# A change to a kernel

A Trainium2 kernel in raw Bass. Each change is traced through the code before it is run; then its result is given, and at the end why.

## The inputs

From the reference program:

~~~python
D_MODEL = 1024
BATCH = 1
SEQ = 128
DEPTH = 2
DEC_BATCH = 1
DEC_SEQ = 256
PAST_LEN = 128
GRID_W = 64
N_EVEN = (DEPTH + 1) // 2
N_ODD = DEPTH // 2
N_MOD = 6
EPS = 1e-6
SSD_HEADDIM = 64
SSD_HEADS = D_MODEL // SSD_HEADDIM
D_SSD = SSD_HEADS * SSD_HEADDIM
SSD_GROUPS = 4
SSD_STATE = 128
SSD_CHUNK = 128
CONV_W = 5
CONV_CH = D_SSD + 2 * SSD_GROUPS * SSD_STATE
D_SGU = D_MODEL
SGU_GROUPS = 4
SGU_GDIM = D_SGU // SGU_GROUPS
SGU_CHUNK = 128
IN_COLS = D_SSD + CONV_CH + 2 * SSD_HEADS + 2 * D_SGU
MLA_HEADS = 8
Q_RANK = 384
KV_RANK = 256
QK_NOPE = 128
QK_ROPE = 64
V_HEAD = 128
QK_DIM = QK_NOPE + QK_ROPE
ROPE_AXIS = QK_ROPE // 2
ROPE_THETA = 10000.0
Q_BLOCK = 128
D_FF = 2816
N_EXPERTS = 8
TOP_K = 2
MOE_BLOCK = 128
kernel_name = 'hybrid_ssd_sgu_mla_dit_step'
~~~

The reference program's inputs, by name, type and shape:

~~~text
x_prompt: float32 [1, 128, 1024]
x_sample: float32 [1, 256, 1024]
c: float32 [1, 1024]
state_ssm: float32 [1, 1, 2, 16, 64, 128]
cache_ckv: float32 [1, 1, 128, 256]
cache_kpe: float32 [1, 1, 128, 64]
c_ctx: float32 [1024]
w_mod: float32 [2, 1024, 6144]
b_mod: float32 [2, 6144]
w_in: float32 [1, 1024, 5152]
conv_w: float32 [1, 5, 2048]
conv_b: float32 [1, 2048]
dt_bias: float32 [1, 2, 16]
a_log: float32 [1, 2, 16]
d_skip: float32 [1, 16]
ssd_norm: float32 [1, 1024]
sgu_norm: float32 [1, 1024]
w_sp: float32 [1, 4, 128, 128]
b_sp: float32 [1, 4, 128]
w_out: float32 [1, 2048, 1024]
ffn_w_gate: float32 [1, 1024, 2816]
ffn_w_up: float32 [1, 1024, 2816]
ffn_w_down: float32 [1, 2816, 1024]
w_dq: float32 [1, 1024, 384]
q_a_norm: float32 [1, 384]
w_uq: float32 [1, 384, 1536]
w_dkv: float32 [1, 1024, 320]
kv_a_norm: float32 [1, 256]
w_ukv: float32 [1, 256, 2048]
q_norm: float32 [1, 192]
k_norm: float32 [1, 192]
w_o: float32 [1, 1024, 1024]
router: float32 [1, 1024, 8]
moe_w_gate: float32 [1, 8, 1024, 2816]
moe_w_up: float32 [1, 8, 1024, 2816]
moe_w_down: float32 [1, 8, 2816, 1024]
~~~

## The kernel

This version passes the check below. Parts that the changes do not touch are left out, as marked.

~~~python
from contextlib import ExitStack
import numpy as np
import concourse.bass as bass
from concourse import mybir
F32 = mybir.dt.float32
I32 = mybir.dt.int32
U32 = mybir.dt.uint32
ACT = mybir.ActivationFunctionType
ALU = mybir.AluOpType
AXX = mybir.AxisListType.X
P = 128
D = 1024
KT = D // P
NT = 3
TOK = NT * P
# ... lines 16 to 27 left out
MH, QR, KVR, NOPE, ROPE, VH = 8, 384, 256, 128, 64, 128
QK = NOPE + ROPE
KTILES = 4
# ... lines 31 to 45 left out
ROWS = 2 * TOK
# ... lines 47 to 54 left out
def constants():
# ... lines 56 to 59 left out
    inv = (np.float32(10000.0) ** (-np.arange(0, ROPE // 2, 2, dtype=np.float32) / np.float32(ROPE // 2))).astype(np.float32)
# ... lines 61 to 72 left out
def hybrid_trunk(nc, x_prompt, x_sample, c, state_ssm, cache_ckv, cache_kpe, c_ctx, w_mod, b_mod,
# ... lines 74 to 78 left out
    with ctx:
# ... lines 80 to 85 left out
        HTXN = sb("HTXN", [P, 2 * KT * TOK])
        HT = HTXN[:, 0:KT * TOK].rearrange("p (k t) -> p k t", k=KT)
        XN = HTXN[:, KT * TOK:].rearrange("p (t d) -> p t d", t=NT)
# ... lines 89 to 91 left out
        beyond, before = CST[:, 4 * P:5 * P], CST[:, 5 * P:6 * P]
# ... lines 93 to 113 left out
        mrow = arena[:, keep_at:keep_at + 1024].rearrange("p (b n) -> p b n", b=2)
# ... lines 115 to 117 left out
        dt_lanes = GB[:, 0, 0:TOK]
        rows = arena[:, keep_at + 1792:keep_at + 1792 + 80 + 2 * QK + KVR]
        dtb_r, alog_r, dsk_r = rows[:, 0:32], rows[:, 32:64], rows[:, 64:80]
        qn_r, kn_r, kvn_r = rows[:, 80:80 + QK], rows[:, 80 + QK:80 + 2 * QK], rows[:, 80 + 2 * QK:]
# ... lines 122 to 139 left out
        steps_of = [sgn_r, mrow.rearrange("p b n -> p (b n)")]
# ... lines 141 to 146 left out
        YT = cv_a[:, 0:2 * KT * TOK].rearrange("p (k t) -> p k t", k=2 * KT)
        aT_a, sg_a, tmp_a = lay([FT * TOK, 2 * TOK, 1024])
# ... lines 149 to 151 left out
        (v4_a, kt_a, kp_a, qt_a, qp_a, kq_a, ckvT_a, ckv_a, kpe_a, qaT_a) = lay(
            [KTILES * D, MH * 512, 4 * 512, MH * TOK, 4 * TOK, 2 * MH * QK, 2 * 512, KTILES * KVR, KTILES * ROPE, 3 * TOK])
        VV = v4_a.rearrange("p (k n) -> p k n", k=KTILES)
        kTn = kt_a.rearrange("p (h t) -> p h t", h=MH)
        kTr = kp_a.rearrange("p (h t) -> p h t", h=4)
        qTn = qt_a.rearrange("p (h t) -> p h t", h=MH)
        qTr = qp_a.rearrange("p (h t) -> p h t", h=4)
        kq_v = kq_a.rearrange("p (b n) -> p b n", b=2)
        KQN = kq_v[:, :, 0:D].rearrange("p b (h n) -> p b h n", h=MH)
        KQR = kq_v[:, :, D:].rearrange("p b (h n) -> p b h n", h=MH)
        ckvT = ckvT_a.rearrange("p (k t) -> p k t", k=2)
        ckv = ckv_a.rearrange("p (k n) -> p k n", k=KTILES)
        kpe = kpe_a.rearrange("p (k n) -> p k n", k=KTILES)
        qaT = qaT_a.rearrange("p (k t) -> p k t", k=3)
# ... lines 166 to 174 stand in the diff
        H2 = XN
        lg_lanes = act_a[:, 0:TOK]
        xe = HTXN[:, 0:NPIECE * KT * P].rearrange("p (i k t) -> p i k t", i=NPIECE, k=KT)
        xrow = XN
        early_y = XN
# ... lines 180 to 228 left out
        nmx, psum_ = stat[:, 200:224], stat[:, 224:248]
# ... lines 230 to 242 left out
        sq_done, ms_ready, rt_ready = sems("sq_done", "ms_ready", "rt_ready")
# ... lines 244 to 250 left out
        qa_ready, ckv_ready, kq_ready, kpe_ready = sems("qa_ready", "ckv_ready", "kq_ready", "kpe_ready")
        mx_ready, pr_ready = sems("mx_ready", "pr_ready")
# ... lines 253 to 260 left out
        MOD_ORDER = [0, 2, 1, 3]
# ... lines 262 to 273 left out
        def ff_chunks(label, wg, wu, wd):
            for j, (f0, n) in enumerate(GU):
# ... lines 276 to 305 left out
        for j, (n0, w_) in enumerate(WO_COLS):
            chunk(("wo", j), (0, kmaj(w_o[0])[:, :, n0:n0 + w_]))
        assert len(chunks) % RING == 0 and sum(w_ for _, w_ in WO_COLS) == D
# ... lines 309 to 312 left out
        def filled(label):
            b, n = place[label]
            return bank_full[b], n
        def drained(label):
            b, n = place[label]
            return bank_free[b], n
# ... lines 319 to 324 left out
        for n, label in enumerate(MOE_FILLS):
# ... lines 326 to 342 left out
        PER = len(MOE_CHUNKS)
        assert PER % MRING == 0
        def moe_landed(label, e):
            n = MOE_CHUNKS.index(label)
            return mslot_full[n % MRING], 16 * (e * (PER // MRING) + n // MRING + 1)
# ... lines 348 to 355 stand in the diff
                 + [("kq", i) for i in range(1, 7)] + [("n", 3)])
        def root_at(label):
            n = ROOTS.index(label)
            return n + 1, stat[:, 8 * n:8 * n + 8]
        const_dram = nc.inline_tensor(consts_np, name="tables").ap()
        iota_dram = nc.inline_tensor(np.tile(np.arange(TOK, dtype=np.float32), (P, 1)), name="slot_numbers").ap()
        x_rows = nc.dram_tensor("expert_rows", [ROWS, D], F32, kind="Internal").ap()
        y_rows = nc.dram_tensor("expert_out", [ROWS, D], F32, kind="Internal").ap()
# ... lines 364 to 367 left out
        def _(pe):
            mm, tp = nc.tensor.matmul, nc.tensor.transpose
            def fill(label, bank=None):
                if bank is None and turn[0] % BANKS == held_bank[0]:
                    turn[0] += 1
                b = turn[0] % BANKS if bank is None else bank
                turn[0] += bank is None
                fills[b] += 1
                place[label] = (b, fills[b])
                if fills[b] > 1:
                    pe.wait_ge(bank_free[b], fills[b] - 1)
                return PSUM[b], bank_full[b]
# ... lines 380 to 387 left out
            def blocks(label, sources):
                bank, full = fill(label)
                for k, src in enumerate(sources):
                    last = tp(bank[:, k * P:(k + 1) * P], src, ident)
                last.then_inc(full, 1)
# ... lines 393 to 395 left out
            bank, full = fill("col")
            tp(bank[:, 0:112], praw[0:112, 0, :], ident[0:112, 0:112])
            tp(bank[:, 112:223], praw[0:111, 1, :], ident[0:111, 0:111]).then_inc(full, 1)
            def to_feature_major(n):
                for t in range(NT):
                    pe.wait_ge(xn_ready, NT * n + t + 1)
                    for half in range(2):
                        blocks(("nt", n, t, half), [XN[:, t, (4 * half + k) * P:(4 * half + k + 1) * P] for k in range(4)])
# ... lines 404 to 407 left out
            def mod_rows(layer, j, at=None):
# ... lines 409 to 411 left out
                bank, full = fill(("mr", layer, j), at)
# ... lines 413 to 417 left out
            def mod_columns(layer, j, at=None):
                pe.wait_ge(*drained(("mr", layer, j)))
                bank, full = fill(("mc", layer, j), at)
                side = MOD_ORDER.index(j) % 2
                for m in range(4):
                    last = mm(bank[:, 2 * m:2 * m + 2], mrow[:, side, m * P:(m + 1) * P], pick[:, 0:2], start=True, stop=True)
                last.then_inc(full, 1)
            def mod_grouped(layer, j):
                label, group = ("mod", layer, j), MOD_GROUP[layer]
                n = group.index(j)
                landed(label)
                w = part(label, KT, 512)
                if n == 0:
                    pe.wait_ge(svz_ready, 1)
                    bank, full = fill(("mr", layer, "group"))
# ... lines 433 to 444 left out
            def mod_group_columns(layer):
                pe.wait_ge(*drained(("mr", layer, "group")))
                bank, full = fill(("mc", layer, "group"))
                n = 2 * len(MOD_GROUP[layer])
                for m in range(4):
                    last = mm(bank[:, 32 * m:32 * m + n], mrow[:, 0, m * P:(m + 1) * P], pick[:, 0:n], start=True, stop=True)
                last.then_inc(full, 1)
            def gate_rows(layer, which, n, sides=(0, 1)):
                pe.wait_ge(mod_ready, layer + 2)
                for s in sides:
                    for half in range(2):
                        bank, full = fill(("gb", n, s, half))
# ... lines 457 to 460 left out
            def token_major(name, label, lhs, kt, width):
                landed(label)
                w = part(label, kt, width)
                for t in range(NT):
                    bank, full = fill((name, t))
# ... lines 466 to 470 left out
            def first_rows(half):
                for t in range(NT):
                    pe.wait_ge(xn_ready, t + 1)
                    blocks(("nt", 0, t, half), [XN[:, t, (4 * half + k) * P:(4 * half + k + 1) * P] for k in range(4)])
# ... lines 475 to 483 left out
            begun = [fill(("xbc", m, "p")) for m in range(4)]
            spare = turn[0] % BANKS
            turn[0] += 1
            def begin(m):
                for k in range(4):
                    mm(begun[m][0][:, 0:TOK], w[:, k, m * P:(m + 1) * P], HT[:, k, :], start=(k == 0), stop=False)
# ... lines 490 to 498 left out
            for j in range(4):
# ... lines 500 to 504 left out
                for m in range(4):
                    bank, full = begun[m] if j == 0 else fill(("xbc", 4 * j + m, "p"))
                    for k in range(4 if j == 0 else 0, KT):
                        last = mm(bank[:, 0:TOK], w[:, k, m * P:(m + 1) * P], HT[:, k, :], start=(k == 0), stop=(k == KT - 1))
# ... lines 509 to 512 left out
                if j == 0:
                    pe.wait_ge(wsp_loaded, 16)
                    blocks("wsp", [praw[:, 2 + g, :] for g in range(SGRP)])
            pe.wait_ge(small_loaded, 16 * 15)
            bank, full = fill("dt_lanes")
            for k in range(KT):
                q = 32 * (k % 4)
                last = mm(bank[q:q + 32, 0:TOK], wdt[:, k, :], HT[:, k, :], start=(k < 4), stop=(k >= 4))
# ... lines 521 to 523 left out
            bank, full = fill("dt")
# ... lines 525 to 533 left out
            for t in range(NT):
                pe.wait_ge(vn_ready, t + 1)
                for half in range(2):
                    bank, full = fill(("sg", t, half))
# ... lines 538 to 542 left out
            for t in range(NT):
                for q in range(3):
                    blocks(("xs", t, q), [CV[:, 4 * q + k, TOK0[t]:TOK0[t] + P] for k in range(4)])
            pe.wait_ge(dta_ready, 1)
            bank, full = fill("cs")
# ... lines 548 to 553 left out
            for t in range(NT):
                bank, full = fill(("cb", t))
# ... lines 556 to 559 left out
            for d in range(2):
                for half in range(2):
                    blocks(("st", d, half), [st_raw[:, d, 4 * half + k, :] for k in range(4)])
            def z_tile(j, t):
                if t == 0:
                    landed(("z", j))
                w = part(("z", j), KT, 512)
                bank, full = fill((("z", j, "p"), t))
                for k in range(KT):
                    last = mm(bank[:, :], HT[:, k, t * P:(t + 1) * P], w[:, k, :], start=(k == 0), stop=(k == KT - 1))
                last.then_inc(full, 1)
                released[("z", j)] = filled((("z", j, "p"), t))
            for t in range(NT):
                z_tile(0, t)
            for d in range(2):
                pe.wait_ge(xde_ready, d + 1)
                for half in range(2):
                    bank, full = fill(("cst", d, half))
# ... lines 578 to 581 left out
            def state_output(t, d):
                for half in range(2):
                    bank, full = fill(("off", t, d, half))
# ... lines 585 to 593 left out
            z_tile(1, 0)
            for d in range(2):
                pe.wait_ge(xde_ready, 3 + d)
                for half in range(2):
                    bank, full = fill(("own", d, half))
                    for g in range(2):
                        gg = 2 * half + g
                        last = mm(bank[:, g * 256:(g + 1) * 256], BT[:, 1 + d, gg * P:(gg + 1) * P], W[:, d, gg * 256:(gg + 1) * 256], start=True, stop=True)
                    last.then_inc(full, 1)
            z_tile(1, 1)
            def decays(i):
                bank, full = fill(("sc", i))
                pe.wait_ge(r_ready, i + 1)
# ... lines 607 to 617 stand in the diff
                if g % 2 == 0:
                    bank, full = fill(("y", t, g // 2))
                pe.wait_ge(wm_ready, i + 1)
                for h in range(HPG):
                    hh = HPG * g + h
# ... lines 623 to 631 left out
            for t in range(NT):
                for half in range(2):
                    blocks(("yu", t, half), [U[:, t, (4 * half + k) * P:(4 * half + k + 1) * P] for k in range(4)])
# ... lines 635 to 637 left out
            for t in range(2):
                for half in range(2):
                    pe.wait_ge(*drained(("yu", t, half)))
                bank, full = fill((("wout", 0, "p"), t))
# ... lines 642 to 644 left out
            for t in range(NT):
                pe.wait_ge(yn_ready, t + 1)
                for half in range(2):
                    blocks(("yy", t, half), [Y[:, t, (4 * half + k) * P:(4 * half + k + 1) * P] for k in range(4)])
# ... lines 649 to 658 left out
            bank, full = fill((("wout", 0, "p"), 2))
# ... lines 660 to 668 left out
            for j, (f0, n) in enumerate(GU):
                label = ("ffn", "gu", j)
                landed(label)
                for m in range(n):
                    for name, at in (("g", 0), ("u", 2048)):
                        w = part(label, KT, n * P, at)
                        bank, full = fill((name, f0 + m))
                        for k in range(KT):
                            last = mm(bank[:, 0:TOK], w[:, k, m * P:(m + 1) * P], HT[:, k, :], start=(k == 0), stop=(k == KT - 1))
# ... lines 678 to 683 left out
            for dp in range(4):
                banks = [fill(("down", dp, t)) for t in range(NT)]
                for fh in range(2):
# ... lines 687 to 689 left out
                    for t in range(NT):
                        for f in range(FH):
                            last = mm(banks[t][0][:, 0:256], aT[:, FH * fh + f, t * P:(t + 1) * P], w[:, f, :],
                                      start=(fh == 0 and f == 0), stop=(fh == 1 and f == FH - 1))
                        if fh == 1:
                            last.then_inc(banks[t][1], 1)
# ... lines 696 to 702 left out
            def turn_ckv(t):
                blocks(("ckvT", t), [ckv[:, t, k * P:(k + 1) * P] for k in range(2)])
            turn_ckv(3)
            def expand(i):
                kind, t = TILES[i]
                if kind == "k":
# ... lines 709 to 712 left out
                    for j in range(4):
                        bank, full = fill(("kv", t, j))
# ... lines 715 to 718 left out
                else:
                    pe.wait_ge(*drained(("qaT", t)))
                    for j in range(4):
# ... lines 722 to 724 left out
                        bank, full = fill(("q", t, j))
# ... lines 726 to 731 left out
            token_major("dkv_p", "dkv", HT, KT, KVR + ROPE)
# ... lines 733 to 736 left out
            for t in range(NT):
                pe.wait_ge(qa_ready, t + 1)
                blocks(("qaT", t), [qa[:, t, k * P:(k + 1) * P] for k in range(3)])
            for i in range(len(TILES)):
                if i + 1 < len(TILES):
                    expand(i + 1)
                pe.wait_ge(kq_ready, i + 1)
                for q in range(2):
                    blocks(("hT", i, q), [KQN[:, i % 2, 4 * q + k, :] for k in range(4)])
                blocks(("hT", i, 2), [kq_v[:, i % 2, D + k * P:D + (k + 1) * P] for k in range(4)])
# ... lines 747 to 778 stand in the diff
            for j, (_, w_) in enumerate(WO_COLS):
                token_major(("wo", j, "p"), ("wo", j), OT, KT, w_)
            gate_rows(1, 5, 3, (0,))
            to_feature_major(3)
            ht_ready(3)
            bank, full = fill("lg_lanes")
            for k in range(KT):
                q = 32 * (k % 4)
                last = mm(bank[q:q + 8, 0:TOK], wrt[:, k, :], HT[:, k, :], start=(k < 4), stop=(k >= 4))
            last.then_inc(full, 1)
            def rows_again(t):
                for half in range(2):
                    blocks(("h2", t, half), [HT[:, 4 * half + k, t * P:(t + 1) * P] for k in range(4)])
            rows_again(0)
            pe.wait_ge(*drained("lg_lanes"))
            bank, full = fill("lg")
# ... lines 795 to 799 left out
            bank, full = fill("rank")
# ... lines 801 to 811 left out
            for q in range(2):
                bank, full = fill(("ga0", q))
# ... lines 814 to 855 left out
            def hidden(e, pieces, kind, j, i):
                bank, full = moe_fill((kind, j, i), e)
# ... lines 858 to 868 left out
                if i > 0 and (kind, j) == ("g", 0):
                    for q in range(2):
                        pe.wait_ge(*moe_drained(("X", i, q), e))
                for k in range(KT):
                    if i == 0 and k % 4 == 0:
                        pe.wait_ge(*moe_landed((kind, j, k // 4), e))
                    wt = moe_part((kind, j, k // 4), 4)[:, k % 4, :]
# ... lines 876 to 885 left out
            def hidden_rest(e, pieces):
                for i in range(NPIECE):
# ... lines 888 to 899 left out
                    for at, kind in ((0, "g"), (256, "u")):
                        if i == 0:
                            pe.wait_ge(*moe_landed((kind, HC, 0), e))
                        wt = moe_part((kind, HC, 0), KT)
# ... lines 904 to 909 left out
                        if kind == "g" and i == len(pieces) - 1:
# ... lines 911 to 967 left out
            def output(e, pieces):
                banks = {}
                for q in range(NDN):
# ... lines 971 to 980 left out
                    for i in (range(len(pieces)) if q == 0 else reversed(range(len(pieces)))):
                        w = pieces[i][1]
                        if q == 0:
                            for h in range(halves(w)):
                                banks[i, h] = moe_fill(("y", i, h), e)
                        for f in (2 * q, 2 * q + 1):
                            if f % 4 == 0:
                                pe.wait_ge(*moe_drained(("T", f // 4, i) if f // 4 < HC else ("T5", i // 2), e))
                            if w == 96:
                                last = output_96(banks[i, 0], banks[i, 1], act_of(f, i, w), wt[:, f % 2, :], f)
                                continue
                            for h in range(2):
                                out = banks[i, h][0][0:w, :] if w > 64 else banks[i, 0][0][h * w:(h + 1) * w, :]
# ... lines 994 to 996 left out
                                if f == FT - 1 and w > 64:
                                    last.then_inc(banks[i, h][1], 1)
                            if f == FT - 1 and w == 64:
                                last.then_inc(banks[i, 0][1], 1)
# ... lines 1001 to 1060 left out
        def _(act):
            act_fn = nc.scalar.activation
            squares = [0]
            def copy(out, in_):
                return act_fn(out, in_, ACT.Copy)
            def square_sum(label, col, src, junk_):
                if label[0] != "n":
                    act.wait_ge(sq_done, squares[0])
                squares[0] += 1
                sq_at[label] = squares[0]
                act_fn(junk_, src, ACT.Square, accum_out=root_at(label)[1][:, col:col + 1]).then_inc(sq_done, 1)
            def root(label, n):
                i, cols = root_at(label)
                act.wait_ge(ms_ready, i)
                act_fn(cols[:, 0:n], cols[:, 0:n], ACT.Sqrt).then_inc(rt_ready, 1)
# ... lines 1076 to 1080 left out
            def bank_of(label):
                return PSUM[place[label][0]]
            def mod_row(layer, j):
                n = MOD_ORDER.index(j)
                if n >= 2:
                    act.wait_ge(*filled(("mc", layer, MOD_ORDER[n - 2])))
                evacuate(("mr", layer, j), [(mrow[:, n % 2, :], bank_of(("mr", layer, j))[:, :])])
            def mod_group(layer):
                if layer == 0:
                    act.wait_ge(*filled(("mc", 0, MOD_ORDER[2])))
                evacuate(("mr", layer, "group"), [(mrow[:, 0, :], bank_of(("mr", layer, "group"))[:, :])])
# ... lines 1092 to 1096 left out
            def modulated(n, layer, i, tiles=range(NT), half=0):
                for t in tiles:
# ... lines 1099 to 1101 left out
                    for k in range(4 * half, 4 * half + 4):
                        last = act_fn(HT[:, k, t * P:(t + 1) * P], bank_of(label)[:, (k % 4) * P:(k % 4 + 1) * P], ACT.Identity,
                                      bias=modT[:, layer, i * KT + k, s:s + 1], scale=modT[:, layer, (i + 1) * KT + k, s:s + 1])
# ... lines 1105 to 1119 left out
            act_fn(sv[:, :, :].rearrange("p s k -> p (s k)"), colT[:, 0, 0:16], ACT.Silu).then_inc(sv_ready, 1)
# ... lines 1121 to 1126 left out
            root(("n", 0), NT)
# ... lines 1128 to 1137 left out
            for col, norm in enumerate((k_norm, q_norm)):
                act.dma_start(gcol[:, col:col + 1], norm[0, 0:NOPE].rearrange("(p o) -> p o", o=1)).then_inc(small_loaded, 16)
                for half in range(2):
                    act.dma_start(gcol[64 * half:64 * half + 64, 2 + col:3 + col],
                                  norm[0, NOPE:].rearrange("(p o) -> p o", o=1)).then_inc(small_loaded, 16)
            act.dma_start(wdt[:, :, :], win[:, :, 3072:3104]).then_inc(small_loaded, 16)
            act.dma_start(wrt[:, :, :], kmaj(router[0])).then_inc(small_loaded, 16)
            def conv_silu(ct):
                act.wait_ge(conv_done, ct + 1)
                act_fn(CV[:, ct, :], CV[:, ct, :], ACT.Silu).then_inc(cv_ready, 1)
            act.wait_ge(raw_zero, 1)
            for ct in range(CCT):
# ... lines 1150 to 1152 left out
                evacuate(("xbc", ct, "p"), [(raw[:, ct % 4, PAD:PAD + P], b[:, 0:P]),
                                            (raw[:, ct % 4, 2 * PAD + P:2 * PAD + P + LAT], b[:, P:TOK])])
# ... lines 1155 to 1158 left out
            evacuate("dt_lanes", [(dt_lanes, bank_of("dt_lanes")[:, 0:TOK])])
# ... lines 1160 to 1162 left out
            act_fn(dtu, dtw, ACT.Exp).then_inc(dt_exp, 1)
            act.wait_ge(small_loaded, 16 * 15)
            act_fn(aexp, alog_r, ACT.Exp).then_inc(dt_exp, 1)
            act.wait_ge(dt_w, 1)
            act_fn(dtv, dtw, ACT.Ln).then_inc(dt_ln, 1)
# ... lines 1168 to 1174 left out
            root("v", NT)
# ... lines 1176 to 1184 left out
            act_fn(ecs, csn, ACT.Exp, scale=-1.0).then_inc(ex_ready, 1)
            act.wait_ge(end_ready, 1)
            act_fn(den, den, ACT.Exp).then_inc(ex_ready, 1)
            act_fn(etot, tot, ACT.Exp).then_inc(ex_ready, 1)
# ... lines 1189 to 1191 left out
            def gate_z(j, t):
                label = (("z", j, "p"), t)
                act.wait_ge(*filled(label))
                act_fn(Z[:, t, 512 * j:512 * j + 512], bank_of(label)[:, :], ACT.Silu).then_inc(drained(label)[0], 1)
# ... lines 1196 to 1202 left out
            def cb_dt(i):
# ... lines 1204 to 1206 left out
                for h in range(HPG):
                    col = 32 * t + HPG * g + h
                    last = act_fn(CD[:, i % 2, h * P:(h + 1) * P], cb_f[:, t, g, :], ACT.Copy, scale=dtt[:, col:col + 1])
# ... lines 1210 to 1214 left out
            for i in range(len(TURNS)):
# ... lines 1216 to 1218 left out
                act_fn(EW[:, i % 2, :], bank_of(("sc", i))[:, :], ACT.Exp).then_inc(drained(("sc", i))[0], 1)
# ... lines 1220 to 1228 left out
            for t in range(NT):
                act.wait_ge(y_ready, t + 1)
                square_sum(("y", t), 0, Y[:, t, :], Z[:, t, :])
                root(("y", t), 1)
            for t in range(NT):
                label = ("yy", t, 0)
                act.wait_ge(*filled(label))
                for k in range(4):
                    last = act_fn(YT[:, k, t * P:(t + 1) * P], bank_of(label)[:, k * P:(k + 1) * P], ACT.Copy, scale=ssdn[:, k:k + 1])
                last.then_inc(drained(label)[0], 1)
            norm_squares(1)
            root(("n", 1), NT)
            gates(1)
            modulated(1, 0, 3)
            for f in range(FT):
# ... lines 1244 to 1246 left out
                act_fn(sg[:, f % 2, :], bank_of(("g", f))[:, 0:TOK], ACT.Silu).then_inc(drained(("g", f))[0], 1)
            mod_group(1)
            norm_squares(2)
            root(("n", 2), NT)
# ... lines 1251 to 1255 left out
            def expanded(i):
                kind, t = TILES[i]
                if i >= 2:
                    act.wait_ge(*filled(("hT", i - 2, 2)))
                for j in range(4):
                    if kind == "k":
                        b = bank_of(("kv", t, j))[:, :].rearrange("p (h n) -> p h n", h=2)
                        evacuate(("kv", t, j), [(KQN[:, i % 2, 2 * j:2 * j + 2, :], b[:, :, 0:NOPE]),
                                                (VV[:, t, 256 * j:256 * j + 256].rearrange("p (h n) -> p h n", h=2), b[:, :, NOPE:])])
                    else:
                        b = bank_of(("q", t, j))[:, 0:384].rearrange("p (h n) -> p h n", h=2)
                        evacuate(("q", t, j), [(KQN[:, i % 2, 2 * j:2 * j + 2, :], b[:, :, 0:NOPE]),
                                               (KQR[:, i % 2, 2 * j:2 * j + 2, :], b[:, :, NOPE:])])
                if kind == "k":
                    if t == 3:
                        act.wait_ge(cache_loaded, 32)
                    else:
                        act.wait_ge(ckv_ready, 3)
                    copy(KQR[:, i % 2, :, :], kpe[:, t, :].unsqueeze(1).broadcast_to([P, MH, ROPE])).then_inc(kpe_ready, 1)
# ... lines 1275 to 1286 stand in the diff
                gain = 0 if kind == "k" else 1
                act.wait_ge(*filled(("hT", i, 0)))
                act_fn(n_to[:, 0:4, t * P:(t + 1) * P], bank_of(("hT", i, 0))[:, :].rearrange("p (k t) -> p k t", k=4), ACT.Copy,
                       scale=gcol[:, gain:gain + 1]).then_inc(drained(("hT", i, 0))[0], 1)
                act.wait_ge(*filled(("hT", i, 2)))
                act_fn(r_to[:, :, t * P:(t + 1) * P], bank_of(("hT", i, 2))[:, :].rearrange("p (k t) -> p k t", k=4), ACT.Copy,
# ... lines 1293 to 1298 stand in the diff
                act.wait_ge(*drained(("dkv_p", t)))
                square_sum("ckv", t, ckv[:, t, :], kq_v[:, 1, 0:KVR])
            root("ckv", NT)
            for t in range(NT):
                evacuate(("dq_p", t), [(qa[:, t, :], bank_of(("dq_p", t))[:, 0:QR])])
# ... lines 1304 to 1306 left out
            root("qa", NT)
            for t in range(NT):
                ckv_turned(t)
            for t in range(NT):
                label = ("qaT", t)
                act.wait_ge(*filled(label))
                for k in range(3):
                    last = act_fn(qaT[:, k, t * P:(t + 1) * P], bank_of(label)[:, k * P:(k + 1) * P], ACT.Copy, scale=qanc[:, k:k + 1])
                last.then_inc(drained(label)[0], 1)
            act.wait_ge(sq_done, squares[0])
# ... lines 1317 to 1330 stand in the diff
                kn = P if t == 0 else TOK
# ... lines 1332 to 1338 stand in the diff
            probs_turned(len(HEAD_TILES) - 2)
            probs_turned(len(HEAD_TILES) - 1)
            norm_squares(3)
            root(("n", 3), NT)
            gates(3, (0,))
            modulated(3, 1, 3)
            evacuate("lg_lanes", [(lg_lanes, bank_of("lg_lanes")[:, 0:TOK])])
# ... lines 1346 to 1350 left out
            act_fn(gpair[:, 0:3], gpair[:, 0:3], ACT.Exp).then_inc(ex8_ready, 1)
# ... lines 1352 to 1356 left out
            def gated(j, i, e):
                act.wait_ge(*moe_filled(("g", j, i), e))
                act_fn(sgm[:, j % 2, i, :], moe_bank_of(("g", j, i))[:, :], ACT.Silu).then_inc(moe_drained(("g", j, i), e)[0], 1)
            for e in range(NE):
# ... lines 1361 to 1371 left out
                for i in range(NPIECE):
                    act.wait_ge(*moe_filled(("gu5", i), e))
                    act_fn(sgm[:, HC % 2, i, 0:256], moe_bank_of(("gu5", i))[:, 0:256], ACT.Silu).then_inc(sg5_ready, 1)
# ... lines 1375 to 1387 left out
        def _(dve):
            v = nc.vector
            steps = [0]
            def then(ins):
                steps[0] += 1
                ins.then_inc(dve_step, 1)
                dve.wait_ge(dve_step, steps[0])
# ... lines 1395 to 1398 left out
            def bank_of(label):
                return PSUM[place[label][0]]
            def inverse_root(label, n, width):
                i, cols = root_at(label)
                cols = cols[:, 0:n]
                v.tensor_scalar(cols, cols, 1.0 / width, EPS, ALU.mult, ALU.add).then_inc(ms_ready, 1)
                dve.wait_ge(rt_ready, i)
                then(v.reciprocal(cols, cols))
                return root_at(label)[1]
            def normalise(n):
                dve.wait_ge(sq_done, sq_at[("n", n)])
                r = inverse_root(("n", n), NT, D)
# ... lines 1411 to 1421 left out
            def add_bias(layer, j):
                label = ("mc", layer, j)
                dve.wait_ge(*filled(label))
                v.tensor_tensor(modT[:, layer, 4 * j:4 * j + 4, :], bank_of(label)[:, 0:8].rearrange("p (m s) -> p m s", s=2),
                                bmodc[:, layer, 4 * j:4 * j + 4].unsqueeze(2).broadcast_to([P, 4, 2]), ALU.add).then_inc(drained(label)[0], 1)
            def add_group_bias(layer):
                label, j0, n = ("mc", layer, "group"), MOD_GROUP[layer][0], len(MOD_GROUP[layer])
                dve.wait_ge(*filled(label))
                for m in range(4):
                    last = v.tensor_tensor(modT[:, layer, 4 * j0 + m:NMOD:4, :],
                                           bank_of(label)[:, 32 * m:32 * m + 2 * n].rearrange("p (j s) -> p j s", s=2),
                                           bmodc[:, layer, 4 * j0 + m:NMOD:4].unsqueeze(2).broadcast_to([P, n, 2]), ALU.add)
# ... lines 1434 to 1500 left out
            v.tensor_tensor(dtx.rearrange("p (t n) -> p t n", t=NT), bank_of("dt")[:, 0:96].rearrange("p (t n) -> p t n", t=NT),
                            dtb_r.unsqueeze(1).broadcast_to([P, NT, 32]), ALU.add).then_inc(drained("dt")[0], 1)
# ... lines 1503 to 1519 left out
            v.scalar_tensor_tensor(dtA.rearrange("p (t n) -> p t n", t=NT), dtt.rearrange("p (t n) -> p t n", t=NT), -1.0,
                                   aexp.unsqueeze(1).broadcast_to([P, NT, 32]), ALU.mult, ALU.mult).then_inc(dta_ready, 1)
            dve.wait_ge(sq_done, sq_at["v"])
            r = inverse_root("v", NT, D)
# ... lines 1524 to 1546 left out
            for n, (to, tri_) in enumerate(((cb_f, upper), (cb_b, lower))):
                for t in range(NT):
                    label = ("cb", t)
                    dve.wait_ge(*filled(("cb", t if n == 0 else NT - 1)))
                    last = v.tensor_tensor(to[:, t, :, :], bank_of(label)[:, :].rearrange("p (g l) -> p g l", g=GROUPS),
                                           tri_.unsqueeze(1).broadcast_to([P, GROUPS, P]), ALU.mult)
                    if n == 1:
                        last.then_inc(drained(label)[0], 1)
            for t in range(NT):
                dve.wait_ge(*drained(("xs", t, 0)))
                dve.wait_ge(*drained(("xs", t, 1)))
                v.tensor_tensor(Y[:, t, :].rearrange("p (h d) -> p h d", h=HEADS), XS[:, t, :].rearrange("p (h d) -> p h d", h=HEADS),
                                dsk_r.unsqueeze(2).broadcast_to([P, HEADS, HD]), ALU.mult).then_inc(y_begun, 1)
            dve.wait_ge(y_begun, NT)
            def add_state_output(t, d, halves_=(0, 1)):
                for half in halves_:
                    label = ("off", t, d, half)
                    dve.wait_ge(*filled(label))
                    o = off[:, half, :]
                    e8_ = ecs[:, 32 * t + 16 * d + 8 * half:32 * t + 16 * d + 8 * half + 8]
                    v.tensor_tensor(o.rearrange("p (h d) -> p h d", h=8), bank_of(label)[:, :].rearrange("p (h d) -> p h d", h=8),
                                    e8_.unsqueeze(2).broadcast_to([P, 8, HD]), ALU.mult).then_inc(drained(label)[0], 1)
                    dve.wait_ge(*drained(label))
                    y = Y[:, t, 512 * half:512 * half + 512]
                    then(v.tensor_tensor(y, y, o, ALU.add))
            dve.wait_ge(ex_ready, 3)
            add_state_output(1, 0)
            add_state_output(2, 1)
            for d in range(2):
# ... lines 1576 to 1579 left out
                then(v.tensor_tensor(s3, s3, etot[:, o:o + 16].unsqueeze(2).broadcast_to([P, HEADS, HD]), ALU.mult))
# ... lines 1581 to 1585 left out
                dve.nop().then_inc(st_upd, 1)
# ... lines 1587 to 1599 left out
            def add_scan(t, half):
                label = ("y", t, half)
                dve.wait_ge(*filled(label))
                y = Y[:, t, 512 * half:512 * half + 512]
                v.tensor_tensor(y, y, bank_of(label)[:, :], ALU.add).then_inc(drained(label)[0], 1)
                if half == 1:
# ... lines 1606 to 1620 stand in the diff
                            dve.wait_ge(*drained((("z", j, "p"), tt)))
                if g % 2 == 0 and i > 0:
                    add_scan(TURNS[i - 1][0], TURNS[i - 1][1] // 2)
            add_scan(NT - 1, 1)
            for t in range(NT):
                dve.wait_ge(sq_done, sq_at[("y", t)])
                r = inverse_root(("y", t), 1, D)
# ... lines 1628 to 1639 left out
            for f in range(FT):
                dve.wait_ge(*drained(("g", f)))
                dve.wait_ge(*filled(("u", f)))
                v.tensor_tensor(aT[:, f, :], sg[:, f % 2, :], bank_of(("u", f))[:, 0:TOK], ALU.mult).then_inc(drained(("u", f))[0], 1)
            add_group_bias(1)
            one_plus_scale(1, (1, 4))
            for dp in range(4):
                gated_update("down", dp, 256 * dp, 256, dp == 3, 1)
# ... lines 1648 to 1671 stand in the diff
                co = cosT[t - 1].unsqueeze(1).broadcast_to([P, MH, 2, 16])
                si = sinT[t - 1].unsqueeze(1).broadcast_to([P, MH, 2, 16])
                v.tensor_tensor(rt[:, 0], x1, co, ALU.mult)
                v.tensor_tensor(rt[:, 1], x2, si, ALU.mult)
                v.tensor_tensor(rt[:, 2], x1, si, ALU.mult)
                then(v.tensor_tensor(rt[:, 3], x2, co, ALU.mult))
                v.tensor_tensor(x1, rt[:, 0], rt[:, 1], ALU.subtract)
                v.tensor_tensor(x2, rt[:, 2], rt[:, 3], ALU.add).then_inc(kq_ready, 1)
            def turned(i):
                kind, t = TILES[i]
                n_to = kTn if kind == "k" else qTn
                label = ("hT", i, 1)
# ... lines 1684 to 1690 stand in the diff
                v.scalar_tensor_tensor(ckv[:, t, :], ckv[:, t, :], r[:, t:t + 1], kvn_r, ALU.mult, ALU.mult).then_inc(ckv_ready, 1)
            dve.wait_ge(sq_done, sq_at["qa"])
            r = inverse_root("qa", NT, QR)
# ... lines 1694 to 1708 stand in the diff
            maximum(0)
            maximum(1)
            for n, (h, t) in enumerate(HEAD_TILES):
                kn = P if t == 0 else TOK
                if n + 2 < len(HEAD_TILES):
                    maximum(n + 2)
                dve.wait_ge(*drained(("s", n)))
# ... lines 1716 to 1723 stand in the diff
            dve.wait_ge(x_updated, 3 * NT)
            normalise(3)
            modulated(3, 1, 3)
            dve.wait_ge(iota_loaded, 16)
            dve.wait_ge(*filled("lg"))
# ... lines 1729 to 1759 left out
            def other(a):
                return a.unsqueeze(1).broadcast_to([P, NE, NE])
            def own(a):
                return a.unsqueeze(2).broadcast_to([P, NE, NE])
# ... lines 1764 to 1771 left out
            then(v.tensor_tensor(rank_at, rank[:, :, 0:8], base.unsqueeze(1).broadcast_to([P, NT, NE]), ALU.add))
# ... lines 1773 to 1895 left out
        def _(pool):
# ... lines 1897 to 1899 left out
            def over(a):
                return a.unsqueeze(2).broadcast_to([P, HEADS, HD])
            def dt_a_steps(i):
# ... lines 1903 to 1906 left out
                g_.tensor_tensor(steps_of[i % 2].rearrange("p (d h l) -> p d h l", d=2, h=HPG),
                                 CST[:, P:3 * P].rearrange("p (d l) -> p d l", d=2).unsqueeze(2).broadcast_to([P, 2, HPG, P]),
                                 a.unsqueeze(3).broadcast_to([P, 2, HPG, P]), ALU.mult).then_inc(r_ready, 1)
# ... lines 1910 to 1994 left out
        def _(sp):
# ... lines 1996 to 2014 left out
            for k in range(2):
                sp.dma_start(y_rows[TOK * k:TOK * k + P], x_prompt[0]).then_inc(y_filled, 16)
                sp.dma_start(y_rows[TOK * k + P:TOK * k + TOK], x_sample[0]).then_inc(y_filled, 16)
# ... lines 2018 to 2053 left out
            sp.wait_ge(kq_ready, len(TILES))
# ... lines 2055 to 2099 left out
~~~

## The check

Each version is built for the chip and then run in the instruction-level simulator with its race detector on. The run must end, and the outputs must be finite and agree with the reference within bounds. A version can fail by a data race, a semaphore race, a deadlock, NaN or inf, wrong values, a read of memory that it has not written, or a refusal by the build. The simulator fills memory that was never written with NaN and refuses most reads of bytes that still belong to an earlier tile. The race detector takes semaphore waits and drains, with what follows from them, as order. Queue order serves between TensorE's matmuls and transposes, except in the row-tile case below; on another engine it does not order a compute instruction's write after an earlier compute instruction's read, whatever the distance. It also counts as data races, when nothing orders them, two engines on one PSUM bank and 32-partition quadrant, reads included; two matmuls from different row tiles of one tiling mode into one bank and quadrant; and two Pool instructions in which different Q7 cores both read or both write the same 16 partitions, the cores being counted from each operand's start partition. A wait on an engine's compute instruction covers its earlier compute instructions. Most reads of SBUF or PSUM bytes last written under another tensor's name are refused, padding included.

## Change 1, to the kernel above

~~~diff
--- before.py
+++ after.py
@@ -166,9 +166,9 @@
         xn_a = HTXN[:, KT * TOK:]
         qa = xn_a[:, 0:3 * QR].rearrange("p (t n) -> p t n", t=NT)
         junk = xn_a[:, 1152:1152 + MH * QK]
-        rt = xn_a[:, 1152:1152 + 1024].rearrange("p (b h a m) -> p b h a m", b=4, h=MH, a=2)
+        rt = mrow.rearrange("p b n -> p (b n)").rearrange("p (b h a m) -> p b h a m", b=4, h=MH, a=2)
         PR = kq_a[:, 0:4 * TOK].rearrange("p (b n) -> p b n", b=4)
-        PT = xn_a[:, 768:768 + 2 * 896].rearrange("p (b n) -> p b n", b=2)
+        PT = [xn_a[:, 0:896], xn_a[:, 896:1792], xn_a[:, 1792:2688], kq_a[:, 4 * TOK:4 * TOK + 896]]
         OT = HT
         (act_a, sgm_a, yt_a, ps_a, iota) = lay([9216, 2 * NPIECE * 512, NPIECE * D, NT * TOK, TOK])
         sgm = sgm_a.rearrange("p (b i n) -> p b i n", b=2, i=NPIECE)
@@ -348,8 +348,8 @@
         def moe_part(label, k):
             return mslot[MOE_CHUNKS.index(label) % MRING].rearrange("p (k n) -> p k n", k=k)
         TILES = [("k", 3), ("k", 0), ("k", 1), ("k", 2), ("q", 0), ("q", 1), ("q", 2)]
-        HEAD_TILES = [(h, t) for h in range(MH) for t in range(NT)]
-        AHEAD = 3
+        HEAD_TILES = [(2 * p + side, t) for p in range(MH // 2) for t in range(NT) for side in range(2)]
+        PAIRS_AHEAD = 2
         TURNS = [(t, g) for t in range(NT) for g in range(GROUPS)]
         w_release, sq_at, added = {}, {}, {}
         ROOTS = ([("n", 0), "v", ("y", 0), ("y", 1), ("y", 2), ("n", 1), ("n", 2), ("kq", 0), "ckv", "qa"]
@@ -607,11 +607,11 @@
                 r = steps_of[i % 2]
                 mm(bank[:, :], beyond, r[:, 0:512], start=True, stop=False)
                 mm(bank[:, :], before, r[:, 512:1024], start=False, stop=True).then_inc(full, 1)
-            z_tile(1, 2)
-            decays(0)
             for d in range(2):
                 pe.wait_ge(st_upd, d + 1)
                 state_output(2 - d, d)
+            z_tile(1, 2)
+            decays(0)
             for i, (t, g) in enumerate(TURNS):
                 if i + 1 < len(TURNS):
                     decays(i + 1)
@@ -747,32 +747,38 @@
             for i in range(len(TILES)):
                 for q in range(3):
                     pe.wait_ge(*drained(("hT", i, q)))
-            def scores(n):
-                h, t = HEAD_TILES[n]
-                bank, full = fill(("s", n))
-                r = 64 * (h % 2)
-                k0, kn = (0, P) if t == 0 else (P, 3 * P)
-                mm(bank[:, 0:kn], qTn[:, h, t * P:(t + 1) * P], kTn[:, h, k0:k0 + kn], start=True, stop=False)
-                mm(bank[:, 0:kn], qTr[r:r + 64, h // 2, t * P:(t + 1) * P], kTr[r:r + 64, h // 2, k0:k0 + kn],
-                   start=False, stop=True).then_inc(full, 1)
+            def scores(m):
+                pair = [(n,) + HEAD_TILES[n] for n in (2 * m, 2 * m + 1)]
+                banks = [fill(("s", n)) for n, _, _ in pair]
+                for (_, h, t), (bank, _) in zip(pair, banks):
+                    k0, kn = (0, P) if t == 0 else (P, 3 * P)
+                    mm(bank[:, 0:kn], qTn[:, h, t * P:(t + 1) * P], kTn[:, h, k0:k0 + kn], start=True, stop=False)
+                for (_, h, t), (bank, full) in zip(pair, banks):
+                    r = 64 * (h % 2)
+                    k0, kn = (0, P) if t == 0 else (P, 3 * P)
+                    mm(bank[:, 0:kn], qTr[r:r + 64, h // 2, t * P:(t + 1) * P], kTr[r:r + 64, h // 2, k0:k0 + kn],
+                       start=False, stop=True).then_inc(full, 1)
             def values(h):
                 for t in range(NT):
-                    pe.wait_ge(*drained(("pT", NT * h + t)))
+                    pe.wait_ge(*drained(("pT", HEAD_TILES.index((h, t)))))
                 bank, full = fill(("o", h))
-                mm(bank[:, 0:P], VV[:, 0, h * VH:(h + 1) * VH], PT[:, h % 2, 0:P], start=True, stop=True)
+                mm(bank[:, 0:P], VV[:, 0, h * VH:(h + 1) * VH], PT[h % 4][:, 0:P], start=True, stop=True)
                 for k in range(3):
-                    last = mm(bank[:, P:3 * P], VV[:, 1 + k, h * VH:(h + 1) * VH], PT[:, h % 2, P + 256 * k:P + 256 * k + 256],
+                    last = mm(bank[:, P:3 * P], VV[:, 1 + k, h * VH:(h + 1) * VH], PT[h % 4][:, P + 256 * k:P + 256 * k + 256],
                               start=(k == 0), stop=(k == 2))
                 last.then_inc(full, 1)
-            for n in range(AHEAD):
-                scores(n)
-            for n, (h, t) in enumerate(HEAD_TILES):
-                if n + AHEAD < len(HEAD_TILES):
-                    scores(n + AHEAD)
-                pe.wait_ge(pr_ready, n + 1)
-                blocks(("pT", n), [PR[:, n % 4, k * P:(k + 1) * P] for k in range(1 if t == 0 else 3)])
-                if t == 1 and h > 0:
-                    values(h - 1)
+            for m in range(PAIRS_AHEAD):
+                scores(m)
+            for m in range(len(HEAD_TILES) // 2):
+                if m + PAIRS_AHEAD < len(HEAD_TILES) // 2:
+                    scores(m + PAIRS_AHEAD)
+                for n in (2 * m, 2 * m + 1):
+                    h, t = HEAD_TILES[n]
+                    pe.wait_ge(pr_ready, n + 1)
+                    blocks(("pT", n), [PR[:, n % 4, k * P:(k + 1) * P] for k in range(1 if t == 0 else 3)])
+                    if t == 1 and h > 1:
+                        values(h - 2)
+            values(MH - 2)
             values(MH - 1)
             for h in range(MH):
                 pe.wait_ge(*drained(("o", h)))
@@ -1275,12 +1281,9 @@
                     act.wait_ge(kpe_ready, i + 1)
                 for j in range(4):
                     act.wait_ge(*drained((kind if kind == "q" else "kv", t, j)))
-                if i > 0:
-                    act.wait_ge(kq_ready, i)
                 squares[0] += 1
                 sq_at[("kq", i)] = squares[0]
                 act_fn(junk, kq_v[:, i % 2, :], ACT.Square).then_inc(sq_done, 1)
-                root(("kq", i), MH)
             def turned(i):
                 kind, t = TILES[i]
                 n_to, r_to = (kTn, kTr) if kind == "k" else (qTn, qTr)
@@ -1293,6 +1296,7 @@
                        scale=1.0 if t in (1, 2) else gcol[:, 2 + gain:3 + gain]).then_inc(drained(("hT", i, 2))[0], 1)
             ckv_turned(3)
             expanded(0)
+            root(("kq", 0), MH)
             for t in range(NT):
                 evacuate(("dkv_p", t), [(ckv[:, t, :], bank_of(("dkv_p", t))[:, 0:KVR]), (kpe[:, t, :], bank_of(("dkv_p", t))[:, KVR:KVR + ROPE])])
             for t in range(NT):
@@ -1317,14 +1321,19 @@
             for i in range(1, len(TILES)):
                 expanded(i)
                 turned(i - 1)
+                if i + 1 < len(TILES):
+                    root(("kq", i), MH)
             turned(len(TILES) - 1)
+            root(("kq", len(TILES) - 1), MH)
             def probs_turned(n):
                 h, t = HEAD_TILES[n]
                 b = bank_of(("pT", n))
+                if t == 0 and h >= 4:
+                    act.wait_ge(*filled(("o", h - 4)))
                 if t == 0:
-                    pair = (PT[:, h % 2, 0:P], b[:, 0:P])
+                    pair = (PT[h % 4][:, 0:P], b[:, 0:P])
                 else:
-                    pair = (PT[:, h % 2, P:896].rearrange("p (k q) -> p k q", k=3)[:, :, (t - 1) * P:t * P],
+                    pair = (PT[h % 4][:, P:896].rearrange("p (k q) -> p k q", k=3)[:, :, (t - 1) * P:t * P],
                             b[:, 0:TOK].rearrange("p (k q) -> p k q", k=3))
                 evacuate(("pT", n), [pair])
             for n, (h, t) in enumerate(HEAD_TILES):
@@ -1332,7 +1341,8 @@
                 act.wait_ge(mx_ready, n + 1)
                 if n >= 4:
                     act.wait_ge(*filled(("pT", n - 4)))
-                act_fn(PR[:, n % 4, 0:kn], bank_of(("s", n))[:, 0:kn], ACT.Exp, bias=nmx[:, n:n + 1], scale=QK ** -0.5,
+                act_fn(PR[:, n % 4, 0:kn], bank_of(("s", n))[:, 0:kn], ACT.Exp, bias=nmx[:, n:n + 1],
+                       scale=root_at(("kq", 4 + t))[1][:, h:h + 1],
                        accum_out=psum_[:, n:n + 1]).then_inc(drained(("s", n))[0], 1)
                 if n >= 2:
                     probs_turned(n - 2)
@@ -1606,15 +1616,13 @@
                     dve.wait_ge(*drained(("y", t, 0)))
                     dve.wait_ge(*drained(label))
                     v.tensor_tensor(Y[:, t, :], Y[:, t, :], Z[:, t, :], ALU.mult).then_inc(y_ready, 1)
+            add_state_output(2, 0)
+            add_state_output(1, 1)
             add_cb_dt(0)
             for i, (t, g) in enumerate(TURNS):
                 scan_weights(i)
                 if i + 1 < len(TURNS):
                     add_cb_dt(i + 1)
-                if i in (1, 2):
-                    add_state_output(2, 0, (i - 1,))
-                if i == 3:
-                    add_state_output(1, 1)
                 if i == 0:
                     for j in range(2):
                         for tt in range(NT):
@@ -1648,24 +1656,35 @@
             dve.wait_ge(x_updated, 2 * NT)
             normalise(2)
             modulated(2, 1, 0)
-            def head_norm(i):
-                kind, t = TILES[i]
-                b = i % 2
+            def head_roots(i):
                 i_root, cols = root_at(("kq", i))
                 dve.wait_ge(sq_done, sq_at[("kq", i)])
                 then(v.tensor_reduce(cols, junk[:, 0:D].rearrange("p (h n) -> p h n", h=MH), AXX, ALU.add))
                 hr = small[:, 256:264]
                 then(v.tensor_reduce(hr, junk[:, D:].rearrange("p (h n) -> p h n", h=MH), AXX, ALU.add))
                 then(v.tensor_tensor(cols, cols, hr, ALU.add))
-                r = inverse_root(("kq", i), MH, QK)
+                return inverse_root(("kq", i), MH, QK)
+            def query_scales(t):
+                r = head_roots(4 + t)
+                then(v.tensor_scalar(r, r, QK ** -0.5, None, ALU.mult))
+            def rotated(i):
+                kind, t = TILES[i]
+                b = i % 2
                 gain = kn_r if kind == "k" else qn_r
-                r8 = r[:, 0:MH].unsqueeze(2)
-                v.tensor_tensor(KQN[:, b, :, :], KQN[:, b, :, :], r8.broadcast_to([P, MH, NOPE]), ALU.mult)
-                last = v.tensor_tensor(KQR[:, b, :, :], KQR[:, b, :, :], r8.broadcast_to([P, MH, ROPE]), ALU.mult)
+                if kind == "k":
+                    r8 = head_roots(i)[:, 0:MH].unsqueeze(2)
+                    v.tensor_tensor(KQN[:, b, :, :], KQN[:, b, :, :], r8.broadcast_to([P, MH, NOPE]), ALU.mult)
+                    last = v.tensor_tensor(KQR[:, b, :, :], KQR[:, b, :, :], r8.broadcast_to([P, MH, ROPE]), ALU.mult)
+                else:
+                    for j in range(4):
+                        dve.wait_ge(*drained(("q", t, j)))
+                    dve.wait_ge(sq_done, sq_at[("kq", i)])
+                    last = dve.nop()
                 if t not in (1, 2):
                     last.then_inc(kq_ready, 1)
                     return
-                then(last)
+                if kind == "k":
+                    then(last)
                 then(v.tensor_tensor(KQR[:, b, :, :], KQR[:, b, :, :], gain[:, NOPE:].unsqueeze(1).broadcast_to([P, MH, ROPE]), ALU.mult))
                 pe_ = KQR[:, b, :, :].rearrange("p h (a f m) -> p h a f m", a=2, f=2)
                 x1, x2 = pe_[:, :, :, 0, :], pe_[:, :, :, 1, :]
@@ -1684,7 +1703,7 @@
                 dve.wait_ge(*filled(label))
                 v.tensor_scalar(n_to[:, 4:8, t * P:(t + 1) * P], bank_of(label)[:, :].rearrange("p (k t) -> p k t", k=4),
                                 gcol[:, 0:1] if kind == "k" else gcol[:, 1:2], None, ALU.mult).then_inc(drained(label)[0], 1)
-            head_norm(0)
+            rotated(0)
             dve.wait_ge(sq_done, sq_at["ckv"])
             r = inverse_root("ckv", NT, KVR)
             for t in range(NT):
@@ -1694,15 +1713,18 @@
             for t in range(NT):
                 v.tensor_scalar(qa[:, t, :], qa[:, t, :], r[:, t:t + 1], None, ALU.mult).then_inc(qa_ready, 1)
             for i in range(1, len(TILES)):
-                head_norm(i)
+                rotated(i)
                 turned(i - 1)
+                if i in (4, 5):
+                    query_scales(i - 4)
             turned(len(TILES) - 1)
+            query_scales(2)
             def maximum(n):
                 h, t = HEAD_TILES[n]
                 kn = P if t == 0 else TOK
                 dve.wait_ge(*filled(("s", n)))
                 then(v.reduce_max(nmx[:, n:n + 1], bank_of(("s", n))[:, 0:kn], AXX))
-                v.tensor_scalar(nmx[:, n:n + 1], nmx[:, n:n + 1], -QK ** -0.5, None, ALU.mult).then_inc(mx_ready, 1)
+                v.tensor_scalar(nmx[:, n:n + 1], nmx[:, n:n + 1], root_at(("kq", 4 + t))[1][:, h:h + 1], -1.0, ALU.mult, ALU.mult).then_inc(mx_ready, 1)
             def head_out(h):
                 dve.wait_ge(*filled(("o", h)))
                 v.tensor_copy(OT[:, h, :], bank_of(("o", h))[:, 0:TOK]).then_inc(drained(("o", h))[0], 1)
@@ -1716,8 +1738,9 @@
                 then(v.reciprocal(psum_[:, n:n + 1], psum_[:, n:n + 1]))
                 pr = PR[:, n % 4, 0:kn]
                 v.tensor_scalar(pr, pr, psum_[:, n:n + 1], None, ALU.mult).then_inc(pr_ready, 1)
-                if t == 2 and h > 0:
-                    head_out(h - 1)
+                if t == 2 and h > 1:
+                    head_out(h - 2)
+            head_out(MH - 2)
             head_out(MH - 1)
             for j, (n0, w_) in enumerate(WO_COLS):
                 gated_update("wo", j, n0, w_, j == len(WO_COLS) - 1, 2)
~~~

### Trace

1. The hunks in order.
- Layout: `rt` moves onto `mrow`; `PT` becomes four buffers, three in `xn_a` (0:2688) and one in `kq_a` (1536:2432).
- `HEAD_TILES` is ordered by head pairs; `PAIRS_AHEAD = 2`.
- PE: `z_tile(1, 2)` and `decays(0)` move behind `state_output(2 - d, d)`.
- PE: `scores(m)` fills two banks; `values(h)`, now called as `values(h - 2)`, reads `PT[h % 4]`.
- ACT `expanded`: `act.wait_ge(kq_ready, i)` and `root` leave; the Square still writes `junk`.
- ACT: `root(("kq", 0))` follows `expanded(0)`; later roots follow `turned(i - 1)`, the last follows `turned(6)`.
- ACT `probs_turned`: new wait on `filled(("o", h - 4))`; Exp takes a pointer scale from `stat`.
- DVE: `add_state_output(2, 0)` and `(1, 1)` move ahead of the scan loop.
- DVE: `head_norm` splits into `head_roots`, `query_scales`, `rotated`; a `dve.nop()` can carry `kq_ready`.
- DVE: loop calls, `maximum` with pointer scalar, `head_out(h - 2)`.

2. The removed wait. `junk` (`xn_a[:, 1152:2688]`) is written by ACT `act_fn(junk, kq_v[:, i % 2, :], ACT.Square)` and read by the two DVE `tensor_reduce` in `head_roots(i)`. What now orders Square i+1 after the reduces of tile i? `root` has `act.wait_ge(ms_ready, i)`, and `ms_ready` rises in `inverse_root`, behind three `then(...)` that cover both reduces. ACT order: expanded(0), root kq0, ..., expanded(1), turned(0), root kq1, expanded(2), ..., expanded(5), turned(4), root kq5, expanded(6), turned(5), turned(6), root kq6. Each Square i+1 has root kq i in front of it. For i = 5: `i + 1 < 7` holds, so root kq5 precedes expanded(6). For the reduces the root wait is enough without the removed one.

3. Counts of `ms_ready` and `rt_ready`. `ROOTS` gives kq0 = 8, ckv = 9, qa = 10, kq1..kq6 = 11..16. DVE calls `inverse_root` in rotated(0), ckv, qa, rotated(1..3), then `query_scales(0)` at i = 4 (kq4), `(1)` at i = 5 (kq5), `(2)` at the end (kq6). ACT roots run 8, 9, 10, 11..16. Both sequences agree with the list.

4. Cycle in the tile loop? Trip 1: ACT turned(0) needs PE hT 0, which needs `kq_ready` 1 from rotated(0), long issued. Root kq1 needs DVE head_roots(1), which needs Square 1, earlier on ACT. Trip 4: DVE rotated(4) needs Square 4, increments `kq_ready` to 5; turned(3) needs hT 3 (`kq_ready` 4); `query_scales(0)` feeds root kq4, which ACT reaches after turned(3). Trip 6: DVE rotated(6), turned(5), turned(6), `query_scales(2)`; ACT turned(6), root kq6. PE issues expand(i+1) ahead of hT i, and ACT evacuates it in expanded(i+1) after root kq i, which depends on no later PE fill. Four plus three banks per trip, as before; every wait has an earlier producer.

5. The `dve.nop()` at i = 4 (`("q", 0)`). It carries `kq_ready` 5, which lets PE read `KQN`/`KQR` side 0. The Trainium skill, "PSUM — Partial Sum Buffer", warns that an increment on a nop is no completion signal for earlier engine instructions. Here the data come from ACT, and the nop stands behind `drained(("q", t, j))` and `sq_done` waits, so those writes are complete. A second question: can this increment overtake that of rotated(3)? ACT Square 4 follows `filled(("hT", 2, 2))`, the fills and drains of ("q", 0, j) and root kq3, and root kq3 precedes the rope tail of rotated(3). So `sq_done` for kq4 does not imply that the add `v.tensor_tensor(x2, rt[:, 2], rt[:, 3], ALU.add).then_inc(kq_ready, 1)` of rotated(3) has finished.

6. Following that. Between that add (meant as value 4) and the nop (meant as value 5) DVE issues turned(2): a wait on `filled(("hT", 2, 1))` and a `tensor_scalar` whose increment DVE does not wait for. Then come waits on ACT's drains of ("q", 0, j) and on `sq_done`. These depend on PE expand(4), which PE issues before `pe.wait_ge(kq_ready, 4)`. No `then`, and no wait that follows from `kq_ready` 4, lies between the add and the nop. The nop runs on the sequencer once earlier instructions are dispatched, not complete. So `pe.wait_ge(kq_ready, 4)` can be met by the add or by the nop. If the nop meets it, PE passes the wait while the rope writes to `x1`, `x2` may be in flight. One wait, two unordered increments that can meet it.

7. The contrast with the old code: there trip 4 ended in `last.then_inc(kq_ready, 1)` on a `tensor_tensor`, an engine instruction, which covers the earlier DVE ones. The other nop, `dve.nop().then_inc(st_upd, 1)`, has its neighbours left out, so it says nothing about this place. At i = 5 and 6 the nop carries no increment and is harmless.

8. `rt` on `mrow`. DVE first writes it in rotated(2). The last PE read of `mrow` is `mod_group_columns(1)`; DVE `add_group_bias(1)` waits `filled(("mc", 1, "group"))` before that. Pool's `steps_of[1]` writes end with the scan, covered through `y_ready`. Between trips the `then` calls order reads of `rt` before its rewrite. The move also frees `junk` from the rope scratch; closed by that wait.

9. SSD reorder. DVE now consumes ("off", 2, 0) and ("off", 1, 1) right after `st_upd`; PE fills them in the same order, then z(1,2) and sc 0. ACT needs z(1,2) and sc 0 later than before, but these depend on DVE steps that come earlier. Part of the ACT order is left out. `st_upd` precedes on DVE, and the printed lines form no cycle.

10. Attention order. n = 6p + 2t + side. PE at m = 4 (n = 8, 9) calls values(0), values(1), which need pT 4 and 5 drained; ACT drains pT n-2 after Exp n, so pT 4, 5 after Exp 6, 7, done. `probs_turned(12)` (h = 4) waits for o 0, filled at m = 4. `PT[2]` is first written at n = 6, `PT[0]` at n = 0 over `qa` and `junk`: Exp 0 follows root kq6, which covers the last reduces. `PT[3]` overlaps `kq_v`, whose PE reads finish before scores. DVE head_out(0) at n = 10 needs o 0, issued at n = 8.

11. Banks at m: up to four scores ahead plus two current, two pT and the o banks. A fill waits on the drain of the bank's previous fill; scores(m+2) needs s banks of pair m-1 or pT banks drained, which come after Exp 2m at most, itself dependent on s 2m filled earlier. `BANKS` is left out. The two rope matmuls use row offsets 0 and 64 but different banks.

12. Values. Exp computes r·s − r·max with r positive, r per token and head, and the token sits on the partition. Rope and gains are linear, so moving r after the matmul is exact up to rounding. ACT reads the scale after `mx_ready`, which follows `then` in `query_scales`.

13. Weighing. `junk`, `rt`, `PT` and the root counts close. The fault is the nop's increment of `kq_ready` at i = 4, unordered with that of rotated(3), met at `pe.wait_ge(kq_ready, 4)` on every schedule as a matter of ordering. The forecast is a semaphore race.

Verdict before the run: it fails with a semaphore race (chance of passing: 30 in 100).

### Result

The version failed with a semaphore race.

~~~text
SemaphoreRace: DVE (I-42996) increments semaphore 180:kq_ready from 4 to 5 and is not ordered after PE (I-2311)'s wait for it >= 4, which can be met by DVE (I-42988) (incremented it to 4) and also by this update: on hardware the wait may pass after either.
~~~

## Trying a fix

Step 6 found this fault: I-42996 is the nop at i = 4, I-42988 the last add of rotated(3), and I-2311 the PE wait for kq_ready >= 4. The nop's increment can be made to follow that add's increment: let DVE wait for kq_ready >= i before the nop.

~~~diff
--- before.py
+++ after.py
@@ -1680,4 +1680,5 @@
                         dve.wait_ge(*drained(("q", t, j)))
                     dve.wait_ge(sq_done, sq_at[("kq", i)])
+                    dve.wait_ge(kq_ready, i)
                     last = dve.nop()
                 if t not in (1, 2):
~~~

Tiles 0 to 3 give four increments, so the wait at i = 4 is met by DVE's earlier work and the nop follows all of them. At i = 5 and 6 the counts 5 and 6 are likewise already due, and the `then` calls of `query_scales` separate the later increments. No cycle or space is added. What remains is a fault in the attention part that the first one hid; the counts traced there close, so a pass is likely. Chance of passing: 77 in 100.

The patched version passed the check.

The run confirms that DVE's wait orders the nop after the increment to 4, with no second fault behind it; it was a simulator run, not one on a chip. The patch cures the fault. An order after PE's wait for 4 would have served as well. The patch gives up the nop's freedom to run before the add of `rotated(3)` completes. At i = 5 and 6 the wait adds nothing, since those nops carry no increment and the `then` calls already cover the counts.

## Why change 1 failed

The rule comes from the Trainium skill, "PSUM — Partial Sum Buffer": a nop needs only earlier instructions dispatched, not complete. Before the change, tile 4's increment sat on a `tensor_tensor`, which the check takes as covering earlier DVE work, and it stood behind the `then` calls of `head_norm(4)`, which the nop of `rotated(4)` no longer has in front of it. Should the nop fire first, PE may pass its wait for 4 while the rope writes are in flight.

The trace in hindsight. Steps 5 and 6 decided it, and they hold in that the nop's increment is unordered with the add's.

Steps 10 and 11 are false in a detail; neither touches the verdict. Step 10 puts `PT[0]` over `qa` and `junk`, but `PT[0]` is `xn_a[:, 0:896]` and lies over `qa` alone; `junk` starts at 1152 and lies under `PT[1]` and `PT[2]`. Step 11 bounds the drains that `scores(m + 2)` needs by Exp 2m, which is too early: if eight banks rotate, `scores(4)` at m = 2 takes the banks of pair 2, the second of which Exp 5 drains.

Step 9 rested on left-out ACT lines, step 11 on the left-out `BANKS`, and the remark on Pool's writes in step 8 on left-out lines. The patched version differs from the failing one by the added wait alone and passed, so those doubts, and the closings on `junk`, `rt`, `PT` and the root counts, are settled for the simulator, not for the chip. The trace named no second independent fault, and the run showed none.

To carry over. When a change moves a counting semaphore's increment from an engine instruction onto a nop, check that the nop is ordered after the previous increment of that semaphore, or after the wait that counts that increment, and not only after the data that the nop announces.
